# A change to a kernel

A Trainium2 kernel in raw Bass for eight cores. Each change is traced through the code before it is run; then its result is given, and at the end why.

## The inputs

From the reference program:

~~~python
D_MODEL = 1024
BATCH = 16
SEQ = 2048
DEPTH = 1
HEAD_DIM = 64
HEADS_PER_GROUP = 4
DILATION_GROUPS = ((128, 1), (512, 4), (2048, 16))
N_ATT_GROUPS = len(DILATION_GROUPS)
N_ATT_HEADS = N_ATT_GROUPS * HEADS_PER_GROUP
ATT_WIDTH = N_ATT_HEADS * HEAD_DIM
ATT_OUT_WIDTH = HEADS_PER_GROUP * HEAD_DIM
BLOCK = 128
POOL_WINDOWS = (2, 4, 8, 16)
N_POOL_GROUPS = len(POOL_WINDOWS)
POOL_WIDTH = D_MODEL
POOL_GROUP_WIDTH = POOL_WIDTH // N_POOL_GROUPS
IN_WIDTH = 3 * ATT_WIDTH + POOL_WIDTH + 2 * D_MODEL
D_FF = -(-8 * D_MODEL // (3 * 256)) * 256
N_ADA = 6
DEEPNORM_ALPHA = (2.0 * DEPTH) ** 0.25
DEEPNORM_BETA = (8.0 * DEPTH) ** -0.25
LN_EPS = 1e-5
kernel_name = "hybrid_dilated_attn_pool_deepnorm_adaln"
def setup_inputs(seed: int = 0) -> dict:
    key = jax.random.key(seed)
    ks = jax.random.split(key, 20)
    f32 = jnp.float32
    nrm = lambda k, shape, s: jax.random.normal(k, shape, f32) * s
    w_in = nrm(ks[3], (DEPTH, D_MODEL, IN_WIDTH), D_MODEL ** -0.5)
    w_in = w_in.at[:, :, 2 * ATT_WIDTH:3 * ATT_WIDTH].multiply(DEEPNORM_BETA)
    return {
        "x": nrm(ks[0], (BATCH, SEQ, D_MODEL), 1.0),
        "c": nrm(ks[1], (BATCH, D_MODEL), 1.0),
        "w_ada": nrm(ks[2], (DEPTH, D_MODEL, N_ADA * D_MODEL), 0.5 * D_MODEL ** -0.5),
        "b_ada": nrm(ks[4], (DEPTH, N_ADA * D_MODEL), 0.02),
        "w_in": w_in,
        "w_branch_att": nrm(ks[5], (DEPTH, ATT_OUT_WIDTH, D_MODEL), ATT_OUT_WIDTH ** -0.5),
        "w_pool_group": nrm(ks[6], (DEPTH, N_POOL_GROUPS, POOL_GROUP_WIDTH, POOL_GROUP_WIDTH), POOL_GROUP_WIDTH ** -0.5),
        "pool_scale": 1.0 + nrm(ks[7], (DEPTH, POOL_WIDTH), 0.1),
        "w_branch_pool": nrm(ks[8], (DEPTH, POOL_WIDTH, D_MODEL), POOL_WIDTH ** -0.5),
        "w_out": nrm(ks[9], (DEPTH, D_MODEL, D_MODEL), DEEPNORM_BETA * D_MODEL ** -0.5),
        "ln1_g": 1.0 + nrm(ks[10], (DEPTH, D_MODEL), 0.02),
        "ln1_b": nrm(ks[11], (DEPTH, D_MODEL), 0.02),
        "w_gate": nrm(ks[12], (DEPTH, D_MODEL, D_FF), D_MODEL ** -0.5),
        "w_up": nrm(ks[13], (DEPTH, D_MODEL, D_FF), D_MODEL ** -0.5),
        "w_down": nrm(ks[14], (DEPTH, D_FF, D_MODEL), DEEPNORM_BETA * D_FF ** -0.5),
        "ln2_g": 1.0 + nrm(ks[15], (DEPTH, D_MODEL), 0.02),
        "ln2_b": nrm(ks[16], (DEPTH, D_MODEL), 0.02),
    }
~~~

## The kernel

This version passes the check below. Parts that the changes do not touch are left out, as marked.

~~~python
import contextlib
import math
from collections import namedtuple
import numpy as np
import concourse.bass as bass
import concourse.mybir as mybir
from concourse.ap import AP
from concourse.bass_utils import run_bass_kernel_spmd
F32 = mybir.dt.float32
BF16 = mybir.dt.bfloat16
ALU = mybir.AluOpType
AF = mybir.ActivationFunctionType
# ... lines 13 to 15 left out
S = 2048
# ... lines 17 to 25 left out
POOL_W = (2, 4, 8, 16)
NW = 6
# ... lines 28 to 40 left out
def const_tables():
# ... lines 42 to 44 left out
    diff = np.where(c < 128, c - k, 128 + (c - 128) - k)
# ... lines 46 to 69 left out
        for _ in range(per):
# ... lines 71 to 73 left out
def spread(fill, n):
    out = []
    done = 0
    for i in range(n):
        upto = (len(fill) * (i + 1) + n - 1) // n
        out.append(fill[done:upto])
        done = upto
    return out
class WorkOrder:
# ... lines 83 to 137 left out
    def qk_units(self, b, ph):
        return [[("qk", b, ph, tt, mc)] for tt in range(4) for mc in range(2)]
    def v_units(self, b, g):
        return [[("v", b, g, pr)] for pr in range(8)]
# ... lines 142 to 147 stand in the diff
    def sequence(self, b, fills):
        if b == 0:
            self.put([("xtile", 0)])
            for i in range(2):
                self.put([("mod", 4 + i), ("mod", i), ("scale1", i)])
            self.put([("xtile", tt) for tt in range(1, 4)] + [("consts1",)])
            for i in range(2, 4):
                self.put([("mod", 4 + i), ("mod", i), ("scale1", i)])
                self.put([("hmod", 0, m) for m in range(4 * (i - 2), 4 * (i - 1))])
            qk, vv = self.qk_units(b, 0), self.v_units(b, 0)
            for tt in range(4):
                for i in range(2):
                    self.put(qk[2 * tt + i])
# ... lines 161 to 166 left out
        mods = [[("mod", it)] for it in range(8, 24)] if b == 0 else []
        folds = [[("foldget",)], [("foldprep",)]] + [[("fold", m2, q)] for m2 in range(4) for q in range(4)]
# ... lines 169 to 184 left out
                merged.append(f)
                merged += extra[len(extra) * i // 8:len(extra) * (i + 1) // 8]
            dealt += spread(merged, 4)
        pj, bd = zip(*[self.pool_units(b, 0, g) for g in range(4)])
        inv = [[[("rden", b, hp, q)] for q in range(4)] for hp in range(2)]
        mul = [[[("att", b, hp, q)] for q in range(4)] for hp in range(2)]
        mixed = self.pooled(pj, bd)
        tail = [[f for u in mixed[a:z] for f in u] for a, z in ((0, 2), (2, 4), (4, 6), (6, 8), (8, 10), (10, 12))]
        for i in range(4):
            tail[2 + i].append(inv[0][i])
            if i < 3:
                tail[3 + i].append(mul[0][i])
        if b > 0:
            for i in range(2):
                late = spread(fills[4 * i:4 * i + 4] if i == 0 else fills[4:], len(dealt[i]))
                dealt[i] = [f for j, f_ in enumerate(dealt[i]) for f in [f_] + late[j]]
        self.attention(b, dealt + tail)
        if b == 0:
            self.put([("scale2",)])
        self.run(bd[3], [inv[1][0], mul[0][3], inv[1][1], mul[1][0], mul[1][1]], 2)
        fills = [inv[1][2], inv[1][3], mul[1][2], mul[1][3]]
# ... lines 206 to 215 stand in the diff
            fill = list(fills[t])
            if t >= 2:
                po, so = divmod(t - 2, 4)
                self.put([("pv", b, po, 2 * so), ("pv", b, po, 2 * so + 1)])
# ... lines 220 to 226 left out
            if t < 24:
                ph, sp = divmod(t, 4)
                for pr in (2 * sp, 2 * sp + 1):
                    self.put([("sc", b, ph, pr)])
# ... lines 231 to 260 left out
    def norm2_units(self, b, hf, part, c0, w, si, lead=1):
# ... lines 262 to 264 left out
        for m in range(KC + 1):
            one = []
# ... lines 267 to 286 left out
    def half(self, b, hf, fills):
# ... lines 288 to 290 left out
        if hf == 1:
            pj, bd = zip(*[self.pool_units(b, 1, g) for g in range(4)])
# ... lines 293 to 386 left out
class Counts:
    def __init__(self, steps):
        self.steps = steps
        self.value = {}
        self.taker = {}
        self.before = {}
        self.bank = {}
# ... lines 394 to 400 left out
        self.total = {}
# ... lines 402 to 405 left out
    def up_by(self, flag, step, n=1):
        self.total[flag] = self.total.get(flag, 0) + n
        self.value[flag, step] = self.total[flag]
    def count_flags(self):
# ... lines 410 to 412 left out
        for s in self.steps:
            k = s[0]
            if k == "feed" and cast_by_pool(s):
                self.up_by("cast", s)
            if k == "hmod":
# ... lines 418 to 423 stand in the diff
                self.up_by(k, s, 2)
            elif k == "scale2":
                self.up_by("scale2", s, 6)
            elif k == "mom":
                self.before[s] = cen.get(s[2], 0)
                self.up_by("mean", s)
                self.up_by("msq", s)
            elif k == "rstd":
                self.before[s] = scl.get(s[2], 0)
                self.up_by("lnvar", s)
                self.up_by("rstd", s)
            elif k == "cen":
                self.up_by("cen", s)
                cen[s[5]] = self.value["cen", s]
            elif k == "scl":
                self.up_by("scl", s)
                scl[s[5]] = self.value["scl", s]
            elif k == "out":
                self.up_by("out", s)
                self.up_by(("do", n_out % 8), s, 16)
                self.out_flag[s] = n_out % 8
                n_out += 1
            elif k == "up":
# ... lines 447 to 449 left out
                self.gate_before[s] = (ups[-5], 1) if same else (("close", s[1], s[2], KC - 1, 1), 0)
            if k == "pp" and s[2] == 0 and s[4] == 3:
                self.up_by("uh", s)
            if (k == "qk" and s[2] == 0) or (k == "v" and s[2] == 0) or k == "pp" or (k == "band" and (s[2] == 1 or s[3] < 2)):
                swap ^= 1
                self.taker[s] = "act" if swap else "dve"
            elif k in ("qk", "v"):
                self.taker[s] = "act"
            elif k == "band":
                self.taker[s] = "dve"
            elif k == "pv":
                self.taker[s] = "act" if s[2] < 2 and s[3] % 2 == 0 else "dve"
# ... lines 462 to 468 stand in the diff
        at = 0
        def fill(name, takings, hold=False):
            nonlocal at
# ... lines 472 to 476 left out
            filled[bk] += 1
            free = taken[bk]
            taken[bk] += takings
            self.bank[name] = Turn(bk, filled[bk], free, extra[bk], taken[bk])
# ... lines 481 to 487 left out
        for s in self.steps:
# ... lines 489 to 521 left out
            elif k in one and (s, 0) not in self.bank:
                for j in range(one[k]):
                    fill((s, j), 1)
        self.banks_filled = filled
    def done(self, step):
# ... lines 527 to 531 left out
    def weights(s):
        k = s[0]
        if k == "mod":
            return [("ada", s[1])]
        if k == "qk":
            return [("qk", s[1], s[2])]
        if k == "v":
# ... lines 539 to 546 stand in the diff
            return [(n, s[1], s[2], s[3] // 2) for n in ("ga", "gb", "fo")]
        if k == "wo":
            return [("wo", s[1], s[2], s[4] // 2)]
        if k == "up" and not (s[1] == NB - 1 and s[2] == 1 and s[3] == len(FGROUPS) - 1):
# ... lines 551 to 558 left out
    def count_loads(self):
# ... lines 560 to 570 left out
        free, landed, held_by = list(range(NW)), [0] * NW, [None] * NW
        self.slot_after = {}
        nxt = 0
        def issue(place):
            nonlocal nxt
            while free and nxt < len(wanted):
                sl, w = free.pop(0), wanted[nxt]
# ... lines 578 to 592 left out
    def wait_ge(self, flag, value):
        if value > self.passed.get(flag.name, 0):
            self.engine.wait_ge(flag, value)
            self.passed[flag.name] = value
class Chip:
# ... lines 598 to 634 left out
    def memory(self):
# ... lines 636 to 638 left out
        self.corr_t = sb("corr_t", [P, 4, 16], F32)
        self.onesm = sb("onesm", [P, P], BF16)
        self.ones_t = sb("ones_t", [P, 64], BF16)
        self.cT_t = sb("cT_t", [P, KC, NB], F32)
# ... lines 643 to 663 left out
        self.t12_t = sb("t12_t", [P, 4, 512], F32)
# ... lines 665 to 669 left out
        self.ybs_f = self.part(self.ybs_t[:].bitcast(F32), 1536, 0, [[512, 3], [1, 512]])
        self.psum = [self.es.enter_context(self.nc.psum_tensor(f"ps{i}", [P, 512], F32)) for i in range(8)]
    def flags(self):
        f = self.flag
        self.full = [f(f"bank_full{i}") for i in range(8)]
        self.taken = [f(f"bank_taken{i}") for i in range(8)]
# ... lines 676 to 684 left out
        self.c1_landed = f("const_landed")
        self.c2_landed = f("bands_landed")
        self.c3_landed = f("later_bias_landed")
        self.cond_ready = f("cond_ready")
# ... lines 689 to 692 left out
        self.h_dve = f("h_by_dve")
        self.exp_ready = f("exp_ready")
        self.keysum_ready = f("key_blocks_summed")
        self.rden_ready = f("rden_ready")
# ... lines 697 to 702 stand in the diff
        self.cast_ready = f("cast_ready")
        self.square_ready = f("square_ready")
        self.pair_ready = f("pair_ready")
        self.stat_seen = f("stat_seen")
# ... lines 707 to 715 left out
    def part(self, t, width, off, dims, p0=0, n=P):
        return AP(t.tensor, t.offset + p0 * width + off, [[width, n]] + [list(d) for d in dims])
    def t1(self, off, dims):
        return self.part(self.T1[:], 8192, off, dims)
    def t2(self, off, dims, p0=0, n=P):
        return self.part(self.T2[:], 8192, off, dims, p0, n)
    def t3(self, off, dims):
        return self.part(self.T3[:], 8192, off, dims)
    def t3f(self, off, dims):
        return self.part(self.T3f, 4096, off, dims)
    def t4(self, off, dims):
        return self.part(self.T4[:], 4096, off, dims)
    def t4b(self, off, dims):
        return self.part(self.T4b, 8192, off, dims)
    def sg(self, off, n):
# ... lines 731 to 736 stand in the diff
        return self.t1(m * 1024 + c0, [[1, w]])
    def h2(self, kk, tt):
        return self.t2(kk * 1024 + tt * 512, [[1, 512]])
# ... lines 740 to 749 left out
    def keysum(self, e, pr, j, n):
        return self.part(self.t12b, 4096, e * 1024 + (pr % 4) * 256 + j * 128, [[1, 128 * n]])
# ... lines 752 to 755 left out
    def stat_wide(self, buf):
        if buf < 3:
            return self.ybs_f[:, buf, :]
# ... lines 759 to 781 left out
def tensor_engine(nc, m, c, steps):
# ... lines 783 to 789 left out
    def landed(w):
        pe.wait_ge(m.w_landed[c.load[w].slot], c.load[w].landed)
        return c.load[w].slot
    def in_sbuf(name):
        t = c.bank[name]
        pe.wait_ge(m.taken[t.bank], t.taken)
# ... lines 796 to 801 left out
    def product(out, pairs):
        for i, (lhsT, rhs) in enumerate(pairs):
            ins = nc.tensor.matmul(out, lhsT, rhs, start=(i == 0), stop=(i == len(pairs) - 1))
        return ins
    for s in steps:
        k = s[0]
        if k == "mod":
            pe.wait_ge(m.cond_ready, 1)
            sl = landed(("ada", s[1]))
            t = opened((s, 0))
            for mc in range(2):
                ins = product(m.psum[t.bank][:, mc * 2:mc * 2 + 2],
                              [(m.w(sl, kk, mc * 128, 128), m.scT_t[:, kk, :]) for kk in range(KC)])
            ins.then_inc(m.full[t.bank], 1)
        elif k == "qk":
            _, b, ph, tt, mc = s
            sl = landed(("qk", b, ph))
            t = opened((s, 0))
            for kk in range(KC):
# ... lines 821 to 824 left out
                ins = nc.tensor.matmul(m.psum[t.bank][:, :], m.w(sl, kk, mc * 128, 128),
                                       m.hT[:, kk, tt * 512:tt * 512 + 512], start=(kk == 0), stop=(kk == KC - 1))
            ins.then_inc(m.full[t.bank], 1)
        elif k == "v":
            _, b, g, pr = s
            sl = landed(("v", b, g))
            h_ready(b, pr // 2 if g == 0 else 3)
            t = opened((s, 0))
            for j in range(2):
                ts = tok_slice(g, 2 * pr + j)
                ins = product(m.psum[t.bank][:, j * 256:j * 256 + 256],
                              [(m.hT[:, kk, ts], m.w(sl, kk, 0, 256)) for kk in range(KC)])
            ins.then_inc(m.full[t.bank], 1)
        elif k == "sc":
# ... lines 839 to 845 left out
            for j in range(2):
                for e in range(2):
                    gb = 2 * pr + j
                    ins = nc.tensor.matmul(
# ... lines 850 to 852 left out
                    if j == 1:
                        ins.then_inc(m.full[ts[e].bank], 1)
        elif k == "pv":
# ... lines 856 to 866 left out
            for j in range(2):
# ... lines 868 to 876 left out
                for e in range(2):
                    every = m.keysum(e, pr, j, 1) if len(keys) > 1 else m.probs(e, pr, j * 256, [[1, 128]])
                    ins = nc.tensor.matmul(m.ps(t.bank, 256 + j * 128, [[1, 128]], 64 * e, 64), m.ones_t[:], every,
                                           start=True, stop=True)
            ins.then_inc(m.full[t.bank], 1)
        elif k == "fold":
            _, m2, q = s
            pe.wait_ge(m.pg_ready, 1)
            sl = landed(("bp", m2))
            t = opened((s, 0))
            for j in range(2):
                g, cc = q, j
                ins = product(m.psum[t.bank][:, j * 256:j * 256 + 256],
                              [(m.pool_map(ec, g, cc * 128, 128), m.w(sl, 2 * g + ec, 0, 256)) for ec in range(2)])
            ins.then_inc(m.full[t.bank], 1)
        elif k == "pp":
            _, b, hf, g, gi = s
            sl = landed(("pi", b, hf, g))
            h_ready(b, 2 * hf + gi // 2)
            t = opened((s, 0))
            for j in range(2):
                tk = hf * HALF + 128 * (2 * gi + j)
# ... lines 899 to 907 stand in the diff
            product(m.psum[t.bank][:, :], [(m.w(sl, kk, cc * 128, 128), m.hT[:, kk, t0:t0 + 512])
                                           for kk in range(KC)]).then_inc(m.full[t.bank], 1)
        elif k == "band":
            _, b, hf, g, cc, tq = s
            pe.wait_ge(m.c2_landed, 32)
            for gi in range(2 * tq + 2):
                in_sbuf((("pp", b, hf, g, gi), 0))
            if hf == 1:
                pe.wait_ge(m.uh_ready, c.value["uh", ("pp", b, 0, g, 3)])
            t = opened((s, 0))
            for i in range(4):
                tau = 1 + 4 * tq + i
                opening = hf == 0 and tau == 1
                ins = nc.tensor.matmul(
                    m.psum[t.bank][:, i * 128:i * 128 + 128], m.u_t[:, g % 2, tau, cc * 128:cc * 128 + 128],
                    m.bands_t[:, g * 3 + (2 if opening else 0), :], start=True, stop=opening)
                if not opening:
                    src = m.uh_t[:, g, cc * 128:cc * 128 + 128] if tau == 1 else m.u_t[:, g % 2, tau - 1, cc * 128:cc * 128 + 128]
                    ins = nc.tensor.matmul(m.psum[t.bank][:, i * 128:i * 128 + 16], src,
                                           m.bands_t[:, g * 3 + 1, 0:16], start=False, stop=True)
            ins.then_inc(m.full[t.bank], 1)
        elif k == "gate":
            _, b, hf, mo, tt = s
            sa, sb = landed(("ga", b, hf, mo // 2)), landed(("gb", b, hf, mo // 2))
# ... lines 932 to 934 left out
            for j, sl in enumerate((sa, sb)):
                t = opened((s, j))
                product(m.psum[t.bank][:, :], [(m.w(sl, kk, fo, 128), m.hT[:, kk, t0:t0 + 512])
# ... lines 938 to 942 left out
            product(m.psum[t.bank][:, :], [(m.watt[:, kc, mo * 128:mo * 128 + 128], m.attT[:, kc, t0:t0 + 512])
                                           for kc in range(2)]).then_inc(m.full[t.bank], 1)
        elif k == "close":
            _, b, hf, mo, tt = s
# ... lines 947 to 953 stand in the diff
            product(m.psum[t.bank][:, :], [(m.w(sl, kk, (mo % 2) * 128, 128), m.h2(kk, tt))
                                           for kk in range(KC)]).then_inc(m.full[t.bank], 1)
        elif k == "wo":
            _, b, hf, tt, mo = s
            sl = landed(("wo", b, hf, mo // 2))
            pe.wait_ge(m.merged_ready, c.value["close", ("close", b, hf, KC - 1, tt)])
            t = opened((s, 0))
            product(m.psum[t.bank][:, :], [(m.w(sl, kk, (mo % 2) * 128, 128), m.t3(kk * 1024 + tt * 512, [[1, 512]]))
                                           for kk in range(KC)]).then_inc(m.full[t.bank], 1)
        elif k == "stat":
            for fed, halved, first, last in s[1]:
# ... lines 965 to 972 left out
                if first:
                    for j in range(len(ts)):
                        opened((key, j))
                for j in range(2):
# ... lines 977 to 980 left out
                    ins = nc.tensor.matmul(out, lh, m.stat_buf(buf, j, w), start=first, stop=last)
                    if last and not (halved and j == 0):
                        ins.then_inc(m.full[t.bank], 1)
            if not last:
                ins.then_inc(m.stat_seen, 1)
        elif k == "upk":
            _, b, hf, tt, kk = s
            for fl in range(3):
                for j, n in enumerate(("wg", "wu")):
                    sl = landed((n, b, hf, fl // 2))
# ... lines 991 to 995 left out
        elif k == "upend":
            _, b, hf, tt = s
            pe.wait_ge(m.h2_ready, c.value["h2", ("h2", b, hf, KC - 1, tt)])
            for fl in range(3):
                for j, n in enumerate(("wg", "wu")):
                    sl = c.load[n, b, hf, fl // 2].slot
                    t = c.bank[("up", b, hf, 0, fl, tt), j]
                    for kk in (KC - 2, KC - 1):
                        ins = nc.tensor.matmul(m.psum[t.bank][:, :], m.w(sl, kk, (fl % 2) * 128, 128), m.h2(kk, tt),
                                               start=False, stop=(kk == KC - 1))
                    ins.then_inc(m.full[t.bank], 1)
        elif k == "up" and not is_block(s):
# ... lines 1008 to 1010 left out
            for j, n in enumerate(("wg", "wu")):
# ... lines 1012 to 1015 left out
                else:
                    sl = landed((n, b, hf, f // 2))
# ... lines 1018 to 1020 left out
        elif k in ("down", "downa"):
# ... lines 1022 to 1025 left out
            sl = landed(("wd", b, hf, fg, mo // 2))
            t = c.bank[name, 0] if k == "down" and split else opened((name, 0))
            for kf in range(split) if k == "downa" else range(split, nf):
# ... lines 1029 to 1032 left out
                ins = nc.tensor.matmul(m.psum[t.bank][:, 0:w], m.w(sl, kf, (mo % 2) * 128, 128), m.act(kf, c0, w),
                                       start=(kf == 0), stop=(kf == nf - 1))
            if k == "down":
                ins.then_inc(m.full[t.bank], 1)
def scalar_engine(nc, m, c, steps):
    act = Lane(nc.scalar)
    def filled(name):
        t = c.bank[name]
        act.wait_ge(m.full[t.bank], t.full)
        return t
# ... lines 1043 to 1051 left out
    nc.scalar.activation(m.scT_t[:], m.cT_t[:], AF.Silu).then_inc(m.cond_ready, 1)
    for s in steps:
# ... lines 1054 to 1060 left out
        elif k == "expset":
            act.wait_ge(m.ones_ready, 3)
            act.wait_ge(m.cond_ready, 1)
            nc.scalar.activation(m.cT_t[:, 0, 0:1], m.eps_t[:], AF.Exp)
        elif k == "qk" and c.taker[s] == "act":
# ... lines 1066 to 1069 left out
            else:
                nc.scalar.copy(dst, src).then_inc(m.taken[t.bank], 1)
        elif k == "v" and c.taker[s] == "act":
            t = filled((s, 0))
            nc.scalar.copy(m.t3(s[3] * 512, [[1, 512]]), m.psum[t.bank][:, :]).then_inc(m.taken[t.bank], 1)
        elif k == "ex":
# ... lines 1076 to 1080 left out
            for j0, nj, w in ([(0, 2, ws[0])] if ws[0] == ws[1] else [(0, 1, ws[0]), (1, 1, ws[1])]):
                ins = nc.scalar.activation(m.probs(e, pr, j0 * 256, [[256, nj], [1, w]]),
                                           m.t4(to + j0 * 256, [[256, nj], [1, w]]), AF.Exp)
            ins.then_inc(m.exp_ready, 1)
# ... lines 1085 to 1109 left out
        elif k == "pp":
            _, b, hf, g, gi = s
            t = c.bank[s, 0]
            if c.taker[s] == "act":
                filled((s, 0))
                act.wait_ge(m.fold_landed[g % 2], 32)
                nc.scalar.copy(m.u_t[:, g % 2, 1 + 2 * gi:3 + 2 * gi, :],
                               m.psum[t.bank][:, :].rearrange("p (a c) -> p a c", c=256)).then_inc(m.taken[t.bank], 1)
            if hf == 0 and gi == 3:
                act.wait_ge(m.taken[t.bank], t.taken)
                nc.scalar.copy(m.uh_t[:, g, :], m.u_t[:, g % 2, 8, :]).then_inc(m.uh_ready, 1)
        elif k == "pq":
            _, b, hf, cc, tq = s
# ... lines 1123 to 1127 left out
            t = filled((s, 0))
            if hf == 0 and tq == 1:
                if b > 0:
                    act.wait_ge(m.diff_ready, c.value["diff", ("diff", b - 1, 1, cc, 0)])
# ... lines 1132 to 1137 stand in the diff
            nc.scalar.activation(m.t2((2 * g + cc) * 1024 + tq * 512, [[1, 512]]), m.psum[t.bank][:, :], AF.Copy,
                                 scale=1.0 / POOL_W[g]).then_inc(m.taken[t.bank], 1)
# ... lines 1140 to 1146 stand in the diff
            elif b + hf > 0:
                t = c.bank[last_up(b, hf), 1]
                act.wait_ge(m.taken[t.bank], t.taken)
            t = filled((s, 0))
            nc.scalar.activation(m.sg_t[:, si, :], m.psum[t.bank][:, :], AF.Sigmoid).then_inc(m.taken[t.bank], 1)
            if mo > 0:
                t = c.bank[("close", b, hf, mo - 1, tt), 0]
                act.wait_ge(m.taken[t.bank], t.taken)
            t = filled((s, 1))
            nc.scalar.activation(m.sg_t[:, si + 1, :], m.psum[t.bank][:, :], AF.Sigmoid).then_inc(m.taken[t.bank], 1)
        elif k == "feed":
# ... lines 1158 to 1161 left out
            if not cast_by_pool(s):
                nc.scalar.copy(m.stat_buf(buf, 0, w), m.y(mo, c0, w))
# ... lines 1164 to 1170 left out
        elif k == "mom":
# ... lines 1172 to 1175 left out
            if (key, 1) in c.bank:
                filled((key, 1))
                t = filled((key, 0))
                nc.scalar.copy(m.st_t[:, mean, 0:w], m.psum[t.bank][:, 0:w]).then_inc(m.mean_ready, 1)
                nc.scalar.activation(m.st_t[:, 0, 0:w], m.psum[t.bank][:, 0:w], AF.Square).then_inc(m.msq_ready, 1)
            else:
# ... lines 1182 to 1184 left out
                nc.scalar.copy(m.st_t[64:128, mean, :], m.psum[t.bank][0:64, :]).then_inc(m.mean_ready, 1)
# ... lines 1186 to 1208 left out
        elif k == "x1":
            _, b, hf, mo, tt = s
            act.wait_ge(m.c1_landed, 64)
# ... lines 1212 to 1220 left out
        elif k == "lnset":
            act.wait_ge(m.ones_ready, 3)
            act.wait_ge(m.cond_ready, 1)
# ... lines 1224 to 1230 left out
def vector_engine(nc, m, c, steps):
    dve = Lane(nc.vector)
    def filled(name):
        t = c.bank[name]
        dve.wait_ge(m.full[t.bank], t.full)
        return t
    def in_sbuf(name):
        t = c.bank[name]
        dve.wait_ge(m.taken[t.bank], t.taken)
# ... lines 1240 to 1242 left out
    for s in steps:
        k = s[0]
        if k == "mod":
# ... lines 1246 to 1248 left out
            nc.vector.tensor_tensor(
                m.modT[:, j0:j0 + 2, :], m.psum[t.bank][:, 0:4].rearrange("p (j b) -> p j b", b=NB),
                m.badaT_t[:, j0:j0 + 2].unsqueeze(2).broadcast_to([P, 2, NB]), ALU.add).then_inc(m.taken[t.bank], 1)
        elif k == "scale1":
# ... lines 1253 to 1255 left out
            nc.vector.tensor_scalar(m.A1[:, 2 * i:2 * i + 2, :], m.modT[:, 8 + 2 * i:10 + 2 * i, :], 1.0, None,
                                    ALU.add).then_inc(m.scale1_ready, 1)
        elif k == "hmod" and s[2] % 2 == 1:
# ... lines 1259 to 1261 left out
            nc.vector.tensor_scalar(m.hT[:, mo, tt * 512:tt * 512 + 512], m.x_stage(tt, mo), m.A1[:, mo, 0:1],
                                    m.modT[:, mo, 0:1], ALU.mult, ALU.add).then_inc(m.h_dve, 1)
        elif k == "hcv":
# ... lines 1265 to 1268 left out
            nc.vector.tensor_scalar(m.hT[:, mo, tt * 512:tt * 512 + 512], m.t3f(q * 2048 + tt * 512, [[1, 512]]),
                                    m.A1[:, mo, b:b + 1], m.modT[:, mo, b:b + 1], ALU.mult, ALU.add).then_inc(m.h_dve, 1)
        elif k == "qk" and c.taker[s] == "dve":
            t = filled((s, 0))
            src, dst = qk_places(m, s, t.bank)
            if s[4] == 0:
                nc.vector.tensor_scalar(dst, src, 0.125, None, ALU.mult).then_inc(m.taken[t.bank], 1)
# ... lines 1276 to 1280 left out
        elif k == "sc":
# ... lines 1282 to 1284 left out
            dve.wait_ge(m.c1_landed, 64)
            if g > 0:
                dve.wait_ge(m.c3_landed, 16)
            for e in range(2):
# ... lines 1289 to 1294 left out
                for j0, nj, w in ([(0, 2, ws[0])] if ws[0] == ws[1] else [(0, 1, ws[0]), (1, 1, ws[1])]):
                    ins = nc.vector.tensor_tensor(
                        m.t4(to + j0 * 256, [[256, nj], [1, w]]), m.ps(t.bank, j0 * 256, [[256, nj], [1, w]]),
                        m.bias_t[:, h:h + 1, 0:w].broadcast_to([P, nj, w]), ALU.add)
                ins.then_inc(m.taken[t.bank], 1)
        elif k == "pv" and c.taker[s] == "dve":
# ... lines 1301 to 1320 left out
            nc.vector.tensor_tensor(dst, src, dst, ALU.add).then_inc(m.taken[t.bank], 1)
        elif k == "att":
            _, b, hp, q = s
            dve.wait_ge(m.rden_ready, c.value["rden", ("rden", b, hp, q)])
            in_sbuf((("pv", b, 4 + hp, 7), 0))
            nc.vector.tensor_tensor(
                m.attT[:, hp, q * 512:q * 512 + 512], m.t1(hp * 4096 + q * 512, [[1, 512]]),
                m.t1(hp * 4096 + 2048 + q * 512, [[1, 512]]), ALU.mult).then_inc(m.att_ready, 1)
        elif k == "diff":
            _, b, hf, cc, tq = s
            in_sbuf((("pq", b, hf, cc, 0), 0))
            in_sbuf((("pq", b, hf, cc, tq), 0))
            u, o = cc * 1024 + tq * 512, cc * 1024 + tq * 512
            if tq == 1:
                nc.vector.tensor_tensor(m.t2(o, [[1, 512]]), m.sg(u - 1, 512), m.sg(u, 512),
                                        ALU.subtract).then_inc(m.diff_ready, 1)
            else:
                if hf == 1:
                    in_sbuf((("pq", b, 0, cc, 1), 0))
# ... lines 1340 to 1345 stand in the diff
            for ec in range(2):
# ... lines 1347 to 1360 stand in the diff
        elif k == "band" and c.taker[s] == "dve":
            _, b, hf, g, cc, tq = s
            t = filled((s, 0))
            o = (2 * g + cc) * 1024 + tq * 512
            if hf == 0 and tq == 0:
                dve.wait_ge(m.c1_landed, 64)
                nc.vector.tensor_scalar(m.t2(o + 16, [[1, 496]]), m.psum[t.bank][:, 16:512], 1.0 / POOL_W[g], None, ALU.mult)
                nc.vector.tensor_tensor(m.t2(o, [[1, 16]]), m.psum[t.bank][:, 0:16], m.corr_t[:, g, :],
                                        ALU.mult).then_inc(m.taken[t.bank], 1)
            else:
                nc.vector.tensor_scalar(m.t2(o, [[1, 512]]), m.psum[t.bank][:, :], 1.0 / POOL_W[g], None,
                                        ALU.mult).then_inc(m.taken[t.bank], 1)
        elif k == "scale2":
            for it in range(8, 24):
                in_sbuf((("mod", it), 0))
            dve.wait_ge(m.c1_landed, 64)
            v = nc.vector
            v.tensor_scalar(m.A2[:], m.modT[:, 32:40, :], 1.0, None, ALU.add).then_inc(m.scale2_ready, 1)
            dve.wait_ge(m.scale2_ready, 1)
            v.tensor_tensor(m.G2[:], m.A2[:], m.prm[:, 0, :].unsqueeze(2).broadcast_to([P, KC, NB]),
                            ALU.mult).then_inc(m.scale2_ready, 1)
            v.tensor_tensor(m.B2[:], m.A2[:], m.prm[:, 1, :].unsqueeze(2).broadcast_to([P, KC, NB]),
                            ALU.mult).then_inc(m.scale2_ready, 1)
            dve.wait_ge(m.scale2_ready, 3)
            v.tensor_tensor(m.B2[:], m.B2[:], m.modT[:, 24:32, :], ALU.add).then_inc(m.scale2_ready, 1)
            v.tensor_scalar(m.GA[:, 0, :, :], m.modT[:, 16:24, :], 1.0 / ALPHA, None, ALU.mult).then_inc(m.scale2_ready, 1)
            v.tensor_scalar(m.GA[:, 1, :, :], m.modT[:, 40:48, :], 1.0 / ALPHA, None, ALU.mult).then_inc(m.scale2_ready, 1)
        elif k == "gate":
            _, b, hf, mo, tt = s
            t = c.bank[s, 0]
# ... lines 1391 to 1396 stand in the diff
        elif k == "close":
            _, b, hf, mo, tt = s
            t = c.bank[("gate",) + s[1:], 1]
            dve.wait_ge(m.taken[t.bank], t.taken)
            t = filled((s, 0))
            nc.vector.tensor_tensor(m.t12_t[:, 2 * tt + 1, :], m.psum[t.bank][:, :], m.sg_t[:, 2 * tt + 1, :],
                                    ALU.mult).then_inc(m.taken[t.bank], 1)
            in_sbuf((("gate",) + s[1:], 2))
            in_sbuf((s, 0))
            nc.vector.tensor_tensor(m.t3(mo * 1024 + tt * 512, [[1, 512]]), m.t12_t[:, 2 * tt, :],
                                    m.t12_t[:, 2 * tt + 1, :], ALU.add).then_inc(m.merged_ready, 1)
        elif k in ("wo", "down"):
# ... lines 1409 to 1421 left out
            nc.vector.scalar_tensor_tensor(m.y(mo, c0, w), m.psum[t.bank][:, 0:w], m.GA[:, gi, mo, b:b + 1], m.y(mo, c0, w),
                                           ALU.mult, ALU.add).then_inc(m.taken[t.bank], 1)
# ... lines 1424 to 1437 left out
        elif k == "scl":
# ... lines 1439 to 1442 left out
            nc.vector.tensor_tensor(y, y, m.st_t[:, 1 + 2 * si, 0:w], ALU.mult).then_inc(m.scl_done, 1)
        elif k == "up":
# ... lines 1445 to 1448 left out
            nc.vector.tensor_tensor(m.act(fl, tt * 512, 512), m.psum[t.bank][:, :], m.sg_t[:, c.gate_place[s], :],
                                    ALU.mult).then_inc(m.taken[t.bank], 1)
def pool_engine(nc, m, c, steps):
# ... lines 1452 to 1454 left out
    def load(w):
        sl = c.load[w].slot
# ... lines 1457 to 1469 left out
        nc.gpsimd.dma_start(out=dst.rearrange("p (k c) -> p k c", c=256), in_=src).then_inc(m.w_landed[sl], 16)
    for w in c.loads_behind.get(-1, ()):
        load(w)
    for i, s in enumerate(steps):
# ... lines 1474 to 1476 left out
        elif s[0] == "late_w":
            q = s[1]
            t = c.bank[("gate", NB - 1, 1, KC - 1, 1), 1]
# ... lines 1480 to 1482 left out
        elif s[0] == "keysum":
            _, b, ph, pr = s
            n = 8 * ph + pr
            if b + n >= 4:
                t = c.bank[("pv", b - (n < 4), (n - 4) % 32 // 8, (n - 4) % 8), 0] if n >= 4 else c.bank[("pv", b - 1, 5, 7), 0]
                pool.wait_ge(m.full[t.bank], t.full)
            pool.wait_ge(m.exp_ready, c.value["ex", ("ex", b, ph, pr, 1)])
            j0 = 0 if (2 * pr) % NBLK[ph // 2] > 0 else 1
            for e in range(2):
                nc.gpsimd.tensor_tensor(m.keysum(e, pr, j0, 2 - j0).rearrange("p (j q) -> p j q", q=128),
# ... lines 1493 to 1498 stand in the diff
            if end and end[0] == "stat":
                pool.wait_ge(m.stat_seen, c.value["stat", end[1]])
            elif end and end[0] == "pair":
                pool.wait_ge(m.pair_ready, c.value["pair", end[1]])
# ... lines 1503 to 1507 left out
        elif s[0] == "pair":
# ... lines 1509 to 1519 left out
            nc.gpsimd.tensor_tensor(m.stat_buf(buf, 0, w), m.y(2 * i2, c0, w), m.y(2 * i2 + 1, c0, w),
                                    ALU.add).then_inc(m.pair_ready, 1)
            pool.wait_ge(m.square_ready, c.value["square", odd])
            nc.gpsimd.tensor_tensor(m.stat_buf(buf, 1, w), m.stat_wide(even[5]), m.stat_wide(odd[5]),
                                    ALU.add).then_inc(m.pair_ready, 1)
        for w in c.loads_behind.get(i, ()):
            load(w)
def sync_engine(nc, m, c, steps):
    sp = Lane(nc.sync)
    sp.engine.dma_start(out=m.cT_t[:], in_=m.cT).then_inc(m.c0_landed, 16)
    sp.engine.dma_start(out=m.badaT_t[:], in_=m.b_adaT).then_inc(m.c0_landed, 16)
    for s in steps:
        k = s[0]
        if k == "xtile":
            tt = s[1]
            if tt == 1:
                behind = c.load[c.wanted[5]]
                sp.wait_ge(m.w_landed[behind.slot], behind.landed)
# ... lines 1538 to 1546 left out
        elif k == "consts1":
            nc.sync.dma_start(out=m.prm[:, 0:4, :], in_=m.lnT).then_inc(m.c1_landed, 16)
            nc.sync.dma_start(out=m.prm[:, 4, :], in_=m.pscaleT).then_inc(m.c1_landed, 16)
            nc.sync.dma_start(out=m.corr_t[:], in_=m.corr_d).then_inc(m.c1_landed, 16)
            nc.sync.dma_start(out=m.bias_t[:, 0:4, :], in_=m.bias_d[:, 0:4, :]).then_inc(m.c1_landed, 16)
        elif k == "consts3":
            behind = c.load["qk", 0, 1]
            sp.wait_ge(m.w_landed[behind.slot], behind.landed)
# ... lines 1555 to 1592 left out
    for d in range(8):
        sp.wait_ge(m.out_landed[d], c.total["do", d])
def qk_places(m, s, bk):
    _, b, ph, tt, mc = s
# ... lines 1597 to 1607 left out
def y_step(key, mo, c0, w):
    b, hf, nrm, part = key
# ... lines 1610 to 1633 left out
def make_in_maps(inputs):
# ... lines 1635 to 1644 left out
    qk = np.concatenate([np.concatenate([q[:, 128 * i:128 * i + 128], kk[:, 128 * i:128 * i + 128]], axis=1) for i in range(6)], axis=1)
# ... lines 1646 to 1677 left out
~~~

## The check

Each version is built for the chip and then run in the instruction-level simulator with its race detector on. The run must end, and the outputs must be finite and agree with the reference within bounds. A version can fail by a data race, a semaphore race, a deadlock, NaN or inf, wrong values, a read of memory that it has not written, or a refusal by the build. The simulator fills memory that was never written with NaN and refuses most reads of bytes that still belong to an earlier tile.

## Change 1, to the kernel above

~~~diff
--- before.py
+++ after.py
@@ -142,6 +142,8 @@
     def pool_units(self, b, hf, g):
         if g == 0:
             return [[("pq", b, hf, cc, tq), ("diff", b, hf, cc, tq)] for cc in range(2) for tq in range(2)], []
+        if g == 1:
+            return [[("pq4", b, hf, cc, tq), ("diff4", b, hf, cc, tq)] for cc in range(2) for tq in range(2)], []
         proj = [[("pp", b, hf, g, gi)] for gi in range(4)]
         band = [[("band", b, hf, g, cc, tq)] for cc in range(2) for tq in range(2)]
         return proj, band
@@ -206,10 +208,8 @@
         fills = self.half(b, 0, fills)
         return self.half(b, 1, fills)
     def pooled(self, pj, bd):
-        out = [[p, d] for p, d in zip(pj[0], pj[1])]
-        for g in range(2, 4):
-            out += [[p, d] for p, d in zip(pj[g], bd[g - 1])]
-        return out
+        out = [[p, q] for p, q in zip(pj[1], pj[0])] + [[p] for p in pj[2]]
+        return out + [[p, d] for p, d in zip(pj[3], bd[2])]
     def attention(self, b, fills):
         values = {ph: self.v_units(b, ph // 2 + 1) for ph in (1, 3)}
         for t in range(26):
@@ -418,6 +418,11 @@
                 self.up_by("h_act" if s[2] % 2 == 0 else "h_dve", s)
             elif k == "hcv":
                 self.up_by("h_dve", s)
+            elif k == "diff4":
+                self.up_by("shift", s, 4 if s[2] == 0 and s[4] == 1 else 3)
+                if s[2] == 0 and s[4] == 0:
+                    self.up_by("lead", s, 2)
+                self.up_by("diff", s)
             elif k in ("scale1", "diff", "ex", "att", "close", "feed", "square", "h2", "x1", "foldprep"):
                 self.up_by(k, s)
             elif k in ("rden", "pair", "keysum"):
@@ -462,7 +467,7 @@
             if k == "band" and s[2] == 0 and s[5] == 0:
                 self.taker[s] = "dve"
     def count_banks(self):
-        one = {"mod": 1, "qk": 1, "v": 1, "sc": 2, "pv": 1, "fold": 1, "pp": 1, "pq": 1, "band": 1, "gate": 3, "close": 1,
+        one = {"mod": 1, "qk": 1, "v": 1, "sc": 2, "pv": 1, "fold": 1, "pp": 1, "pq": 1, "pq4": 1, "band": 1, "gate": 3, "close": 1,
                "wo": 1, "down": 1, "up": 2}
         filled, taken, extra = [0] * 8, [0] * 8, [None] * 8
         held = [False] * 8
@@ -539,8 +544,8 @@
             return [("v", s[1], s[2])]
         if k == "pp":
             return [("pi", s[1], s[2], s[3])]
-        if k == "pq":
-            return [("pi", s[1], s[2], 0)]
+        if k in ("pq", "pq4"):
+            return [("pi", s[1], s[2], 1 if k == "pq4" else 0)]
         if k == "fold":
             return [("bp", s[1])]
         if k in ("gate", "close"):
@@ -697,6 +702,8 @@
         self.att_ready = f("att_ready")
         self.uh_ready = f("uh_ready")
         self.diff_ready = f("token_difference_ready")
+        self.shift_done = f("shifted_sum_done")
+        self.lead_done = f("leading_sum_done")
         self.pg_ready = f("pool_map_ready")
         self.merged_ready = f("merged_ready")
         self.fed = f("stat_fed")
@@ -731,6 +738,10 @@
         return self.part(self.sg_t[:], 2048, off, [[1, n]])
     def hist(self, cc):
         return self.cT_t[:, 4 + cc, 0:1]
+    def hist4(self, cc):
+        return self.part(self.cT_t[:], 16, 1 + 3 * cc, [[1, 3]])
+    def row4(self, n, off, w):
+        return self.part(self.t12_t[:], 2048, 640 * (n % 3) + off, [[1, w]])
     def ps(self, bk, off, dims, p0=0, n=P):
         return self.part(self.psum[bk][:], 512, off, dims, p0, n)
     def y(self, m, c0, w):
@@ -899,9 +910,9 @@
                 ins = product(m.psum[t.bank][:, j * 256:j * 256 + 256],
                               [(m.hT[:, kk, tk:tk + 128], m.w(sl, kk, 0, 256)) for kk in range(KC)])
             ins.then_inc(m.full[t.bank], 1)
-        elif k == "pq":
+        elif k in ("pq", "pq4"):
             _, b, hf, cc, tq = s
-            sl = landed(("pi", b, hf, 0))
+            sl = landed(("pi", b, hf, 1 if k == "pq4" else 0))
             h_ready(b, 2 * hf + tq)
             t = opened((s, 0))
             t0 = hf * HALF + tq * 512
@@ -947,7 +958,8 @@
             sl = landed(("fo", b, hf, mo // 2))
             for cc in range(2):
                 pe.wait_ge(m.diff_ready, c.value["diff", ("diff", b, hf, cc, tt)])
-            for g in range(1, 4):
+                pe.wait_ge(m.diff_ready, c.value["diff", ("diff4", b, hf, cc, tt)])
+            for g in range(2, 4):
                 for cc in range(2):
                     in_sbuf((("band", b, hf, g, cc, tt), 0))
             t = opened((s, 0))
@@ -1132,6 +1144,14 @@
                 act.wait_ge(m.cond_ready, 1)
                 nc.scalar.copy(m.hist(cc), m.psum[t.bank][:, 511:512])
             nc.scalar.copy(m.sg(cc * 1024 + tq * 512, 512), m.psum[t.bank][:, :]).then_inc(m.taken[t.bank], 1)
+        elif k == "pq4":
+            _, b, hf, cc, tq = s
+            n = 2 * cc + tq
+            t = filled((s, 0))
+            if n == 3:
+                act.wait_ge(m.diff_ready, c.value["diff", ("diff4", b, hf, 0, 0)])
+                act.wait_ge(m.shift_done, c.value["shift", ("diff4", b, hf, 0, 1)])
+            nc.scalar.copy(m.row4(n, 3, 512), m.psum[t.bank][:, :]).then_inc(m.taken[t.bank], 1)
         elif k == "band" and c.taker[s] == "act":
             _, b, hf, g, cc, tq = s
             t = filled((s, 0))
@@ -1140,7 +1160,7 @@
         elif k == "gate":
             _, b, hf, mo, tt = s
             si = 2 * tt
-            act.wait_ge(m.diff_ready, c.value["diff", ("diff", b, hf, 1, 1)])
+            act.wait_ge(m.diff_ready, c.value["diff", ("diff4", b, hf, 1, 1)])
             if mo > 0:
                 t = c.bank[("gate", b, hf, mo - 1, tt), 2]
                 act.wait_ge(m.taken[t.bank], t.taken)
@@ -1340,6 +1360,26 @@
                 nc.vector.tensor_tensor(m.t2(o, [[1, 1]]), m.hist(cc) if hf == 1 else m.sg(u, 1), m.sg(u, 1), ALU.subtract)
                 nc.vector.tensor_tensor(m.t2(o + 1, [[1, 511]]), m.sg(u, 511), m.sg(u + 1, 511),
                                         ALU.subtract).then_inc(m.diff_ready, 1)
+        elif k == "diff4":
+            _, b, hf, cc, tq = s
+            n = 2 * cc + tq
+            first = hf == 0 and tq == 0
+            in_sbuf((("pq4", b, hf, cc, tq), 0))
+            dve.wait_ge(m.shift_done, c.value["shift", s] - (1 if hf == 0 and tq == 1 else 0))
+            v, out = nc.vector, (2 + cc) * 1024 + tq * 512
+            c0 = 16 if first else 0
+            ins = v.scalar_tensor_tensor(m.t2(out + c0, [[1, 512 - c0]]), m.row4(n, 3 + c0, 512 - c0), -3.0,
+                                         m.ybs_f[:, n % 2, c0:512], ALU.mult, ALU.add)
+            if first:
+                dve.wait_ge(m.c1_landed, 64)
+                lead = m.ybs_f[:, n % 2, 0:16]
+                done = c.value["lead", s] - 2
+                v.tensor_tensor(lead, lead, m.row4(n, 3, 16), ALU.add).then_inc(m.lead_done, 1)
+                dve.wait_ge(m.lead_done, done + 1)
+                v.scalar_tensor_tensor(lead, lead, 4.0, m.corr_t[:, 1, :], ALU.mult, ALU.mult).then_inc(m.lead_done, 1)
+                dve.wait_ge(m.lead_done, done + 2)
+                ins = v.scalar_tensor_tensor(m.t2(out, [[1, 16]]), m.row4(n, 3, 16), -4.0, lead, ALU.mult, ALU.add)
+            ins.then_inc(m.diff_ready, 1)
         elif k == "foldprep":
             dve.wait_ge(m.pg_landed, 16)
             dve.wait_ge(m.c1_landed, 64)
@@ -1347,14 +1387,14 @@
                 for g in range(4):
                     ins = nc.vector.tensor_scalar(m.pool_map(ec, g, 0, 256), m.sg(ec * 1024 + g * 256, 256),
                                                   m.prm[:, 4, 2 * g + ec:2 * g + ec + 1],
-                                                  1.0 / POOL_W[g] if g == 0 else 1.0, ALU.mult, ALU.mult)
+                                                  1.0 / POOL_W[g] if g < 2 else 1.0, ALU.mult, ALU.mult)
             ins.then_inc(m.pg_ready, 1)
         elif k == "pp" and c.taker[s] == "dve":
             _, b, hf, g, gi = s
             t = filled((s, 0))
             dve.wait_ge(m.fold_landed[g % 2], 32)
             for gg in (g - 2, g + 2):
-                if 1 <= gg < 4 and (hf == 1 or gg < g):
+                if 2 <= gg < 4 and (hf == 1 or gg < g):
                     dve.wait_ge(m.uh_ready, c.value["uh", ("pp", b, 0, gg, 3)])
             nc.vector.tensor_copy(m.u_t[:, g % 2, 1 + 2 * gi:3 + 2 * gi, :],
                                   m.psum[t.bank][:, :].rearrange("p (a c) -> p a c", c=256)).then_inc(m.taken[t.bank], 1)
@@ -1391,6 +1431,8 @@
             dve.wait_ge(m.taken[t.bank], t.taken)
             if mo > 0:
                 dve.wait_ge(m.merged_ready, c.value["close", ("close", b, hf, mo - 1, tt)])
+            else:
+                dve.wait_ge(m.diff_ready, c.value["diff", ("diff4", b, hf, 1, 1)])
             t = filled((s, 2))
             nc.vector.tensor_tensor(m.t12_t[:, 2 * tt, :], m.psum[t.bank][:, :], m.sg_t[:, 2 * tt, :],
                                     ALU.mult).then_inc(m.taken[t.bank], 1)
@@ -1493,6 +1535,29 @@
                                         m.probs(e, pr, j0 * 256, [[256, 2 - j0], [1, 128]]),
                                         m.probs(e, pr, j0 * 256 - 128, [[256, 2 - j0], [1, 128]]),
                                         ALU.add).then_inc(m.keysum_ready, 1)
+        elif s[0] == "diff4":
+            _, b, hf, cc, tq = s
+            n = 2 * cc + tq
+            t = c.bank[("pq4", b, hf, cc, tq), 0]
+            pool.wait_ge(m.taken[t.bank], t.taken)
+            if n >= 2:
+                pool.wait_ge(m.diff_ready, c.value["diff", ("diff4", b, hf, 0, n - 2)])
+            done = c.value["shift", s] - (4 if hf == 0 and tq == 1 else 3)
+            v, total = nc.gpsimd, m.ybs_f[:, n % 2, :]
+            if hf == 0 and tq == 0:
+                v.memset(m.row4(n, 0, 3), 0.0).then_inc(m.shift_done, 1)
+            else:
+                pool.wait_ge(m.cond_ready, 1)
+                if tq == 1:
+                    t = c.bank[("pq4", b, hf, cc, 0), 0]
+                    pool.wait_ge(m.taken[t.bank], t.taken)
+                v.tensor_copy(m.row4(n, 0, 3), m.hist4(cc) if tq == 0 else m.row4(n - 1, 512, 3)).then_inc(m.shift_done, 1)
+            pool.wait_ge(m.shift_done, done + 1)
+            v.tensor_tensor(total, m.row4(n, 2, 512), m.row4(n, 1, 512), ALU.add).then_inc(m.shift_done, 1)
+            pool.wait_ge(m.shift_done, done + 2)
+            v.tensor_tensor(total, total, m.row4(n, 0, 512), ALU.add).then_inc(m.shift_done, 1)
+            if hf == 0 and tq == 1:
+                v.tensor_copy(m.hist4(cc), m.row4(n, 512, 3)).then_inc(m.shift_done, 1)
         elif s[0] == "feed" and cast_by_pool(s):
             _, key, mo, c0, w, buf = s
             end = c.buffer_free[s]
~~~

### Trace

1. Hunks in order.
- `pool_units`: group 1 becomes `pq4`/`diff4`.
- `pooled`: 4 × [pq4, pq], 4 × [pp g2], 4 × [pp g3, band g2].
- `count_flags`: `shift` +4 at hf 0, tq 1, else +3; `lead` +2 at hf 0, tq 0; `diff` +1.
- `count_banks`, `weights`: `pq4` takes one bank and the `pi` weight of group 1.
- `flags`: `shift_done`, `lead_done`.
- Views: `hist4` in `cT_t`, `row4` in `t12_t`.
- PE: `pq4` product; close waits for `diff4`, bands from g 2.
- ACT: `pq4` copy into `row4`; gate waits for `diff4`.
- DVE: `diff4`, fold scale for g < 2, `uh` range, one gate wait.
- Pool: `diff4` sums into `ybs_f`.

2. Arithmetic. Mean of four minus x is (x1+x2+x3−3x)/4. The DVE line uses `-3.0` and adds the three-term sum, and the fold supplies `1.0 / POOL_W[g]`. For the first 16 tokens, (sum+x)·4·corr − 4x, divided by 4, is corr·(sum+x) − x. That is right if `corr_t` holds 1/count, which the band path (multiply by `corr_t` instead of `1.0 / POOL_W[g]`) supports. The table itself is left out.

3. Indices. `row4` starts at fp32 words 0, 640, 1280 for n = 0, 1, 2, and n = 3 returns to 0. Each is 515 words; the last ends at 1794 < 2048, with no overlap. `hist4` covers words 1–3 and 4–6 of 16; `hist` uses 8 and 10 with NB 2; `expset` writes word 0. The output offset `(2 + cc) * 1024 + tq * 512` equals the old band offset for g = 1.

4. Counts. For hf 0, n = 0: memset, add, add gives 3. For n = 1: copy, add, add, hist copy gives 4; `done` subtracts 4, and DVE waits for value − 1, thus three. n = 2 gives 3, n = 3 gives 4: 3, 7, 10, 14. DVE waits for 3, 6, 10, 13. `lead` gives 2 per cc, with waits done+1 and done+2. `diff_ready` is raised by DVE alone in step order. All agree.

5. Does `row4` meet `keysum`, apparently the same memory through `t12b`? Tail units 0–3 run at t = 20, 21. The keysum wait indexes pv by `(n - 4) % 32 // 8`, which fits phases 0–3 only; their pv steps end at t = 17. ACT writes after `filled((s, 0))`, so after PE passed those pv products, and the Trainium skill's TensorE page says matmuls complete in program order. Closed for that reading.

6. Slot reuse inside a half. ACT at n = 3 rewrites words 3–514, read earlier by DVE n = 0, Pool n = 0, and Pool n = 1 through `m.row4(n - 1, 512, 3)`. It waits for `diff4` (0,0) and for the whole `shift` value of (0,1), here 7. That closes all three, and n = 1's hist copy too. `ybs_f[n % 2]` is rewritten by Pool at n = 2, 3 only after `diff4` n − 2. Closed.

7. Pool on Pool. The skill's GPSIMD page says consecutive Pool instructions are no barrier between cores, but these operands stay on the same partitions. The dependent adds wait at done+1 and done+2. `hist4(0)`, written at n = 1, is past n = 2's wait before hf 1 reads it; `hist4(1)` is past the wait in hf 1, n = 0. Closed.

8. T2 timing. Group 1's region 2048–4095 is now written at t = 20, 21 instead of t = 22, 23. Whether phase 5's q/k lies there is in `qk_places`, left out. Band g 2 keeps t = 24, 25, which suggests an ordered layout. Not decided by printed lines.

9. Who may overwrite `row4` after n = 3 in hf 0? DVE gate (mo 0) writes `t12_t[:, 2 * tt, :]`: words 0–511 and 1024–1535. DVE close writes `t12_t[:, 2 * tt + 1, :]`: words 512–1023 at tt = 0. Pool's last instruction of n = 3, `v.tensor_copy(m.hist4(cc), m.row4(n, 512, 3))`, reads words 512–514, since `640 * (3 % 3)` is 0. The two meet exactly there.

10. Is that read ordered before close(b, 0, 0, 0)? The gate's new wait is `diff4` (1,1), and that DVE step waits for `shift` minus 1, so 13 of 14; the hist copy raises 14. Waits on `shift_done`: DVE in `diff4`, ACT at n = 3 for (0,1) only, Pool itself. The next one that can cover 14 is in hf 1, after every close of hf 0. Step 6 closed the n = 1 copy, because ACT at n = 3 waits for its full value; nothing does this for the n = 3 copy.

11. Could a later Pool act carry the order? Pool's later work near there is weight loads, which PE sees through `w_landed`. Close 0 needs `fo` 0. The order of first use is pi1, pi0, pi2, pi3, ga0, gb0, fo0, and `NW` is 6. If phase 5's weights are already released, fo0 takes pi1's slot, freed at step `pq4` (1,1). Pool issues `loads_behind` of that step before it handles `diff4` (1,1), so this load precedes the hist copy and gives no order. The load freed by pq (1,1) comes after the copy, but would carry ga of the next mo pair, used from mo = 2. DVE gate mo waits for `merged_ready` of close mo − 1, so close 0 comes first. The slot code is partly left out, so this closing path is not wholly excluded, but printed lines show none.

12. `ybs_f` in hf 1. `stat_wide` uses the same three buffers when `buf < 3`, and half 1 takes fills from half 0. Pool's `diff4` has no wait on statistic buffers. Gate orders later ACT squares through `diff4` (1,1); squares placed among the `pq4` units would not be ordered. That interleaving is in left-out lines, so it is a possible second conflict.

13. Operands. Pool touches SBUF only; ACT reads PSUM and writes fp32; DVE takes two SBUF inputs starting at partition 0. `hist4` is written at hf 0, tq 1 before hf 1 reads it, and `row4` words 0–2 are set by the memset or copy before use. No reason for refusal or NaN shows.

14. Weighing. The arithmetic, counts and row rotation hold. The exposed place is the n = 3 history copy: Pool reads words 512–514 with an increment no engine outside Pool waits for before close 0, and close 0 rewrites them. In time the copy runs well before, so values would probably be right, but a detector of unordered accesses should report it. The `ybs_f` sharing adds to the same kind of risk. The forecast is a data race, with doubt left by the unseen load placement.

Verdict before the run: it fails with a data race (chance of passing: 42 in 100).

### Result

The version failed with a data race.

~~~text
RaceCondition: Single-core race (core 0)
WRITE(t12_t) without proper synchronization with prior op READ(t12_t) which is Pool instruction #128, but this WRITE is only synchronized with Pool instructions through #127.
Prior Instruction I-575 :  PL TensorCopy out=[dt.float32@cT_t_set+4:[[16, 128], [1, 3]]] in=[dt.float32@t12_t_set+512:[[2048, 128], [1, 3]]]  update:S[shifted_sum_done]++1
Current Instruction I-17992 : DVE TensorTensor out=[dt.float32@t12_t_set+512:[[2048, 128], [1, 512]]] in=[dt.float32@ps6_set:[[512, 128], [1, 512]], dt.float32@sg_t_set+512:[[2048, 128], [1, 512]]] op=AluOpType.mult  update:S[bank_taken6]++1
~~~

## Trying a fix

Steps 9 and 10 found this fault. Pool instruction #128, I-575, is the `hist4` copy of n = 3; DVE's I-17992 is the close write at `t12_t` offset 512, ordered only through #127. The first gate must wait for the full `shift` value.

~~~diff
--- before.py
+++ after.py
@@ -1434,4 +1434,5 @@
             else:
                 dve.wait_ge(m.diff_ready, c.value["diff", ("diff4", b, hf, 1, 1)])
+                dve.wait_ge(m.shift_done, c.value["shift", ("diff4", b, hf, 1, 1)])
             t = filled((s, 2))
             nc.vector.tensor_tensor(m.t12_t[:, 2 * tt, :], m.psum[t.bank][:, :], m.sg_t[:, 2 * tt, :],
~~~

In hf 0 the first DVE gate now waits for 14 rather than 13, so every later close write follows the copy. In hf 1 the last value is already awaited and nothing changes. Pool raises 14 with no further wait, so no deadlock should arise, and no total changes. The remaining doubt is `ybs_f`: statistics mixed into the pool units of hf 1 may share its buffers without order, and the first fault may have hidden that. Chance of passing: 66 in 100.

The patched version failed with a data race.

~~~text
RaceCondition: Single-core race (core 0)
WRITE(t12_t) without proper synchronization with prior op READ(t12_t) which is Pool instruction #202, but this WRITE is only synchronized with Pool instructions through #199.
Prior Instruction I-726 :  PL TensorTensor out=[dt.bfloat16@t12_t_set+2560:[[4096, 128], [1, 512]]] in=[dt.float32@t12_t_set:[[2048, 128], [1, 512]], dt.float32@t12_t_set+512:[[2048, 128], [1, 512]]] op=AluOpType.add  update:S[pair_ready]++1
Current Instruction I-15457 : ACT TensorCopy out=[dt.float32@t12_t_set+3:[[2048, 128], [1, 512]]] in=[dt.float32@ps6_set:[[512, 128], [1, 512]]]  update:S[bank_taken6]++1
~~~

### A second try, on top of the first

The first fault is gone; a hidden one shows. Pool instruction #202, I-726, is the second add of `pair`. It reads `stat_wide` operands in `t12_t` words 0-511 and 512-1023 and writes `stat_buf` from word 1280. ACT's I-15457 copies `ps6_set` into `row4` from word 3, so n is 0 or 3; it is ordered with Pool only through #199. Thus `t12_t` also serves the statistics, and likely the fills of half 0, dealt among the pool units of half 1, meet `row4` there. `ybs_f` has the same sharing, as trace step 12 feared. A wait for the pairs alone at the `row4` copies would not save statistics that PE still has to read. The repair has to part the two lifetimes. Emitting the fills before the units of half 1 does so for both tensors.

~~~diff
--- before.py
+++ after.py
@@ -291,4 +291,7 @@
         if hf == 1:
             pj, bd = zip(*[self.pool_units(b, 1, g) for g in range(4)])
+            for unit in fills:
+                self.put(unit)
+            fills = []
             self.run([f for u in self.pooled(pj, bd) for f in u] + bd[3], fills, 1)
         merge = self.merge_units(b, hf)
~~~

With the fills first, ACT reaches the first `pq4` copy of half 1 after the last `mom`, whose full bank follows PE's statistic products, and these follow the pairs. Pool's sums then wait for ACT's copy, so `ybs_f` is covered too. Counts, banks and loads are derived from the new step order. The risks are the left-out lines of `half`: they may need a filled list or keep part of it, and the fills may end before their last `mom`. Chance of passing: 62 in 100.

The patched version passed the check.

The pass confirms both orders together: the close write follows the Pool history copy, and the `row4` copies of half 1 no longer meet unordered statistics. The `ybs_f` doubt has no message of its own, and the patched version was not run on a chip. Both edits remove real faults, but the second orders more than the fault needs. That the fills could be emitted early rested on left-out lines of `half`. Among what is given up is their overlap with the other pool units of half 1, although only group 1's use these buffers.

## Why change 1 failed

Two rules decide the case. First, a wait lowered to leave out a trailing instruction protects nothing which that instruction reads; a later writer of those words must be ordered after that instruction, by a wait that covers the last count, by another chain of waits or by an explicit drain. The rule comes from the first message and from the code's waits. Before the change, no Pool copy read `t12_t` there. On a chip nothing orders that pair either; the copy would very likely finish long before `close` (not run), so harm is possible but unproven.

Second, matmuls of TensorE among themselves and DMAs of one queue apart, two users of the same words of a buffer, at least one of them writing, may be mixed in the step order only if each use ends before the other begins and a wait chain or an explicit drain carries that order. The `pair` read in the second message shows statistics in `t12_t`, and the pass with the fills put first bears the mixing out. Before the change the pool units of half 1 worked through `sg`, `u_t`, `uh_t` and T2, so the mixing did not meet `t12_t` or `ybs_f` in the printed lines.

The trace in hindsight. The forecast was right. For the first fault, steps 9 and 10 decided it: the read of words 512–514, the wait of "13 of 14", and `close` as writer. Recounted, the rows, the counts 3, 7, 10, 14 and the DVE waits 3, 6, 10, 13 hold.

Step 11 rested on left-out slot code; the message settles it, since no load carried the order. Step 8 rested on left-out `qk_places`, and step 10's words on hf 1 partly on left-out `half`.

Step 12 asked the right question, but of `ybs_f` alone. The second message shows the sharing in `t12_t`, whose statistic views are left out, while steps 5 and 9 looked there only for `keysum`, the gate and `close`. Whether `ybs_f` alone would have raced is not settled; the patched version puts the fills before the pool units of half 1, so it does not test that.

To carry over. When an instruction is added behind the last one that another engine waits for, and that wait is lowered to leave it out, list every buffer it reads as well as writes. For each later writer of these, and each later reader of what it writes, find a wait that covers the new count, another chain of waits or an explicit drain that gives the order. When a step borrows a buffer, also list its other users among the work dealt between such steps, and part their lifetimes.
